# A change to a kernel

A Trainium2 kernel in raw Bass for eight cores. Each change is traced through the code before it is run; then its result is given, and at the end why.

## The inputs

From the reference program:

~~~python
D_MODEL = 2048
BATCH = 8
SEQ = 2048
DEPTH = 1
HEAD_DIM = 128
N_HEADS_SB = 8
N_HEADS_FOX = 8
D_SB = N_HEADS_SB * HEAD_DIM
D_FOX = N_HEADS_FOX * HEAD_DIM
D_FF = -(-8 * D_MODEL // (3 * 256)) * 256
Q_BLOCK = 128
RMS_EPS = 1e-6
SPLIT_SIZES = (D_SB, D_SB, D_SB, D_FOX, D_FOX, D_FOX, N_HEADS_FOX, D_MODEL, D_MODEL)
SPLIT_POINTS = (D_SB, 2 * D_SB, 3 * D_SB,
                3 * D_SB + D_FOX, 3 * D_SB + 2 * D_FOX, 3 * D_SB + 3 * D_FOX,
                3 * D_SB + 3 * D_FOX + N_HEADS_FOX,
                3 * D_SB + 3 * D_FOX + N_HEADS_FOX + D_MODEL)
D_IN = 3 * D_SB + 3 * D_FOX + N_HEADS_FOX + 2 * D_MODEL
kernel_name = "hybrid_stickbreak_forgetting_gated_block"
def setup_inputs(seed: int = 0) -> dict:
    key = jax.random.key(seed)
    ks = jax.random.split(key, 14)
    f32 = jnp.float32
    def dense(k, fan_in, fan_out):
        return jax.random.normal(k, (DEPTH, fan_in, fan_out), f32) * (fan_in ** -0.5)
    def gain(k):
        return 1.0 + 0.02 * jax.random.normal(k, (DEPTH, D_MODEL), f32)
    return {
        "x": jax.random.normal(ks[0], (BATCH, SEQ, D_MODEL), f32),
        "norm_mix_pre": gain(ks[1]),
        "norm_mix_post": gain(ks[2]),
        "w_in": dense(ks[3], D_MODEL, D_IN),
        "b_forget": 3.0 + 0.1 * jax.random.normal(ks[4], (DEPTH, N_HEADS_FOX), f32),
        "w_branch_sb": dense(ks[5], D_SB, D_MODEL),
        "w_branch_fox": dense(ks[6], D_FOX, D_MODEL),
        "w_out": dense(ks[7], D_MODEL, D_MODEL),
        "norm_ffn_pre": gain(ks[8]),
        "norm_ffn_post": gain(ks[9]),
        "w_ffn_gate": dense(ks[10], D_MODEL, D_FF),
        "w_ffn_up": dense(ks[11], D_MODEL, D_FF),
        "w_ffn_down": dense(ks[12], D_FF, D_MODEL),
    }
~~~

## The kernel

This version passes the check below. Parts that the changes do not touch are left out, as marked.

~~~python
import numpy as np
import ml_dtypes
from contextlib import ExitStack
import concourse.bass as bass
import concourse.mybir as mybir
from concourse.bass_utils import run_bass_kernel_spmd
F32 = mybir.dt.float32
BF16 = mybir.dt.bfloat16
U8 = mybir.dt.uint8
AF = mybir.ActivationFunctionType
ALU = mybir.AluOpType
AX = mybir.AxisListType
D = 2048
# ... lines 14 to 17 left out
KC = D // 128
FC = DFF // 128
NB = S // 128
TH = 1024
TB = TH // 128
EPS = 1e-6
SCALE = 128 ** -0.5
# ... lines 25 to 28 left out
M = 118.125
# ... lines 30 to 32 left out
M5, M4, M3, M1, M2, M7, M6 = range(7)
NM = FC
NQ = 7 * NM
# ... lines 36 to 62 left out
        self.before = {}
# ... lines 64 to 209 left out
def build_nc():
# ... lines 211 to 222 left out
    xn = nc.dram_tensor("x", [S, D], F32, kind="ExternalInput").ap()
    grow = nc.dram_tensor("grow", [4, 128, D], F32, kind="ExternalInput").ap()
    out = nc.dram_tensor("out", [S, D], F32, kind="ExternalOutput").ap()
    OTs = nc.dram_tensor("OTs", [HX, 128, S], BF16).ap()
    Ls = nc.dram_tensor("Ls", [NH, NB, 128], F32).ap()
    mixs = nc.dram_tensor("mixs", [S, D], F32).ap()
    hs = nc.dram_tensor("hs", [S, D], F32).ap()
    u2s = nc.dram_tensor("u2s", [S, D], BF16).ap()
    ffs = nc.dram_tensor("ffs", [S, D], F32).ap()
    with ExitStack() as top:
        top.enter_context(nc.sbuf_tensor("arena", [128, ARENA], U8))
        def at(name, kb, shape, dtype):
            return nc.alloc_sbuf_tensor_at(name, shape, dtype, offset=BASE + int(kb * 1024))
# ... lines 236 to 242 left out
        ssum = at("ssum", 3.3125, [128, 64], F32)
        rst = at("rst", 3.5625, [128, 64], F32)
# ... lines 245 to 256 left out
        eps_f = cf[:, 512:513]
        xs = [at(f"xs{i}", M + 8 * i, [128, D], F32) for i in range(NXS)]
        ut = [at(f"ut{i}", M + 40 + 4 * i, [128, D], BF16) for i in range(2)]
        g1 = at("g1", M + 48, [128, D], F32)
        sqj = at("sqj", M + 56, [128, D], BF16)
        wsx = at("wsx", M + 60, [128, KC, 128], F32)
        rs1 = at("rs1", M + 68, [128, 64], F32)
        qT = [at("qT0", 195.75, [128, S], BF16), at("qT1", M + 2, [128, S], BF16)]
        kT = [at("kT0", 199.75, [128, S], BF16), at("kT1", M + 6, [128, S], BF16)]
        V = [at("V0", 203.75, [128, NB, 128], BF16), at("V1", M + 10, [128, NB, 128], BF16)]
        Ost = [at(f"Ost{i}", M + i, [128, 512], BF16) for i in range(2)]
        WT = [at("WT0", 38.125, [128, 12, 512], BF16), at("WT1", M + 14, [128, 16, 512], BF16)]
        Pr = at("Pr", 50.125, [128, S], BF16)
        Wr = [at(f"W{i}", M + 30 + 4 * i, [128, S], BF16) for i in range(4)]
        Lhi = at("Lhi", M + 46, [128, 1024], F32)
        Llo = [at(f"Llo{i}", M + 50 + 4 * i, [128, 1024], F32) for i in range(2)]
        kp = [at(f"kp{i}", M + 58 + 8 * i, [128, S], F32) for i in range(2)]
        lg = [at(f"lg{i}", M + 58 + 8 * i, [128, S], F32) for i in range(2)]
        sgt = [at(f"sg{i}", k, [128, 512], F32) for i, k in enumerate(
            [195.75 + 2 * i for i in range(6)] + [M + k for k in (50, 52, 46, 48, 66, 68)])]
        OT = [at(f"OT{i}", M + k, [128, TH], BF16) for i, k in enumerate(
            (22, 24, 26, 28, 62, 64, 70, 72, 74, 16, 18, 20, 54, 56, 58, 60))]
        Mg = [at(f"merged{i}", M + k, [128, 4, TH], BF16) for i, k in enumerate((0, 8, 30, 38))]
        gm = [at(f"gm{i}", k, [128, D], F32) for i, k in enumerate((195.75, 86.125, M + 80, M + 56))]
        ost = [[at(f"ost{s}_{i}", k, [128, 512], F32) for i, k in enumerate(ks)] for s, ks in enumerate((
            (203.75, 205.75, M + 46, M + 48, M + 50),
            [94.125 + 2 * i for i in range(5)],
            [M + 72 + 2 * i for i in range(4)] + [4.0],
            [M + 76 + 2 * i for i in range(5)]))]
        junk = [at(f"junk{s}", k, [128, 512], BF16) for s, k in enumerate((M + 52, 104.125, 0.0, M + 86))]
        g2 = [at(f"g2_{h}", k, [128, D], F32) for h, k in enumerate((54.125, 150.125))]
        hb = [at(f"hb{h}", k, [128, D], F32) for h, k in enumerate((62.125, 158.125))]
        xb = [at(f"xb{h}", k, [128, D], F32) for h, k in enumerate((70.125, 166.125))]
        ub = [at(f"ub{h}", k, [128, D], BF16) for h, k in enumerate((70.125, 166.125))]
        st1 = [at(f"hst{h}", k, [128, 2], F32) for h, k in enumerate((78.125, 206.125))]
        u2T = at("u2T", 54.125, [128, KC, TH], BF16)
# ... lines 293 to 301 stand in the diff
                for i, k in enumerate((6.125, 14.125, 38.125))]
        comb = [at(f"comb{i}", k, [128, 8, 128], BF16) for i, k in enumerate(
            [22.125 + 2 * i for i in range(8)] + [46.125 + 2 * i for i in range(4)])]
        wl = [at(f"wl{i}", 54.125 + 4 * i if i < 8 else M + 64 + 4 * (i - 8), [128, KC, 128], BF16) for i in range(11)]
        zb = [at(f"zf{i}", 6.125 + 8 * i, [128, D], F32) for i in range(3)]
        zh = [at(f"zh{i}", 30.125 + 8 * i, [128, D], F32) for i in range(3)]
        banks = []
        pairs = []
        for i in range(4):
            t = top.enter_context(nc.psum_tensor(f"ps{i}", [128, 1024], F32))
            pairs.append(t)
            banks += [t[:, 0:512], t[:, 512:1024]]
        zp = [pairs[1], pairs[2]]
        plan = Plan()
        P = plan.pieces
        NP = plan.steps
        NSB = NP // 2
        front = front_order()
        def flat(t):
            return t[:, :, :].rearrange("p a b -> p (a b)")
        def uTs(k, a, b):
            return uTh[a // TH][:, k, a % TH:a % TH + b - a]
        items = [wqkv_t[hh // NH * 24 + j * 8 + hh % NH] for hh in range(HX) for j in (1, 0, 2)]
        items += [wg_t[c + j * KC] for c, j in GSEQ] + [wb_t[0], wb_t[1]]
        NA = len(items)
        for hf in range(2):
            for c in range(0 if hf else 3, KC + 2):
                items += [wg_t[c + j * KC] for j in range(2) if c < KC]
# ... lines 330 to 332 left out
        for hf in range(2):
# ... lines 334 to 385 left out
        for hf in range(2):
# ... lines 387 to 412 left out
        s_op, s_oe, s_oq, s_rr, s_rl = (sem(n) for n in ("out_mm", "out_copied", "out_sq", "row_sums", "row_rstd"))
# ... lines 414 to 417 left out
        s_t2 = sems("u2T_in", TB)
        s_half = [sems(f"w_half{i}_", 2) for i in range(3)]
        s_pd, s_es, s_cd, s_ca = (sem(n) for n in ("prod_mm", "ysum_done", "comb_dve", "comb_act"))
# ... lines 421 to 456 left out
        def stored(e, s, n=32):
            for k in range(NST):
                e.wait_ge(s_st[s][k], 16 * len(range(k, n, NST)))
# ... lines 460 to 472 left out
        hp0 = spread(2 * TB, KC - 3)
# ... lines 474 to 498 left out
        for hf in range(2):
# ... lines 500 to 507 left out
        for hf in range(2):
# ... lines 509 to 659 left out
        def tensor_branch(e, hf, c, j, w):
            for tc in range(2):
                if c > 0:
                    e.wait_ge(s_br, branch_n(hf, c - 1, j, tc))
                elif hf:
                    e.wait_ge(s_oq, 28 + 2 * j + tc + 1)
# ... lines 666 to 676 left out
        def tensor_mix(e, hf, jw):
# ... lines 678 to 682 left out
            for what, c, j in mix_order(hf):
# ... lines 684 to 688 left out
                else:
                    for tc in range(2):
                        if c > (0 if hf else 3):
                            e.wait_ge(s_sg, gate_n(hf, c - 1, j, tc))
                        elif hf:
                            e.wait_ge(s_oq, 24 + 2 * j + tc + 1)
# ... lines 695 to 704 left out
        def tensor_out(e, s, jw, ng, nchunks=4):
            hf = s % 2
            for n in range(nchunks):
                for g in range(ng):
# ... lines 709 to 714 left out
                    for tb in range(TB):
                        if g == 0:
                            if n:
                                e.wait_ge(s_oq, 32 * s + 8 * (n - 1) + tb + 1)
                            elif s < 2:
                                if tb == 0:
                                    e.wait_ge(s_sg, 64 * hf + 64)
                                elif tb == 4:
                                    e.wait_ge(s_br, 64 * hf + 64)
                            else:
                                e.wait_ge(s_dv, dve_n(hf, NM // 2 - 1, (V_CG, V_CG, V_WG, V_WG, V_A11, V_CU, V_WU, V_A21)[tb]))
                                if tb == 0:
                                    e.wait_ge(s_ac, act_n(hf, NM // 2 - 1, A_G11))
                        for k in range(4):
                            lhs = Mg[g][:, k, tb * 128:(tb + 1) * 128] if s < 2 else aT[:, 4 * g + k, tb * 128:(tb + 1) * 128]
                            ins = e.matmul(out=banks[tb], lhsT=lhs, rhs=w[:, k * 512:(k + 1) * 512],
                                           start=(g == 0 and k == 0), stop=(g == ng - 1 and k == 3))
                        if g == ng - 1:
                            ins.then_inc(s_op, 1)
                    if g < ng - 1:
                        ins.then_inc(s_used, 1)
                    jw += 1
            return jw
        A_S5G, A_G12, A_CPG, A_XG, A_G21, A_G11, A_S5U, A_G22, A_CPU, A_XU = range(10)
        V_DG, V_WG, V_CG, V_DU, V_A12, V_WU, V_A21, V_A11, V_CU, V_A22 = range(10)
        def act_n(hf, p, what):
            return 10 * (NM // 2 * hf + p) + what + 1
        def dve_n(hf, p, what):
            return 10 * (NM // 2 * hf + p) + what + 1
        def comb_made(e, hf, q):
# ... lines 745 to 751 stand in the diff
            if q < 12:
                w_freed(e, LAST[hf] - 5 + q // 2)
            else:
                e.wait_ge(s_pd, NQ * hf + q - 12 + 1)
        def block_in(e, hf, m, x):
            a, b = block_slot(hf, m, x)
            e.wait_ge(s_half[a][b], block_count[hf, m, x])
            return half[a][b]
        BANK = {M5: 2, M4: 3, M3: 2, M1: 0, M2: 3, M7: 0, M6: 1}
        def tensor_gateup(e, hf):
            for q in range(NQ):
                m, t = divmod(q, 7)
                p, up = divmod(m, 2)
# ... lines 765 to 771 stand in the diff
                    e.wait_ge(s_dv, dve_n(hf, p, V_DU if up else V_DG))
                elif t in (M7, M6):
                    e.wait_ge(s_ac, act_n(hf, p, A_CPU if up else A_CPG))
                elif p == 0:
                    e.wait_ge(s_oq, 32 * (hf + 1) + 24 + bank + 1)
                else:
                    e.wait_ge(s_dv, dve_n(hf, p - 1, V_A21 if up else V_WG))
                w = comb_tile(hf, q)
                for k in range(8):
                    ins = e.matmul(out=banks[bank], lhsT=w[:, k, :], rhs=YS[t][:, k, :],
                                   start=(t in (M5, M4) and k == 0), stop=(k == 7), skip_group_check=True)
                ins.then_inc(s_pd, 1)
        def tensor_last(e, jw):
            for tb in range(TB):
                e.wait_ge(s_oq, 96 + 16 + tb + 1)
                for f in range(FC):
                    if tb == 0 and f % 4 == 0:
                        w_ready(e, jw + f // 4)
                    ins = e.matmul(out=banks[tb], lhsT=aT[:, f, tb * 128:(tb + 1) * 128],
                                   rhs=flat(wl[f // 4])[:, (f % 4) * 512:(f % 4 + 1) * 512],
                                   start=(f == 0), stop=(f == FC - 1))
                ins.then_inc(s_lp, 1)
        def tensor_program(e):
            tensor_front(e)
            tensor_attention(e)
            jw = NA
            for hf in range(2):
                jw = tensor_mix(e, hf, jw)
                jw = tensor_out(e, hf, jw, 4)
# ... lines 801 to 804 left out
        def scalar_front_stat(e, i):
# ... lines 806 to 811 left out
            e.activation(out=rs1[:, 16 + i:17 + i], in_=rs1[:, i:i + 1], func=AF.Ln, scale=1.0 / D,
                         bias=eps_f).then_inc(s_stat, 1)
            e.wait_ge(s_stat, 3 * i + 2)
            e.activation(out=rs1[:, 32 + i:33 + i], in_=rs1[:, 16 + i:17 + i], func=AF.Exp,
                         scale=-0.5).then_inc(s_stat, 1)
        def scalar_front(e):
            e.wait_ge(s_warm, 1)
            e.activation(out=rs1[:, 63:64], in_=rs1[:, 63:64], func=AF.Exp, scale=-0.5)
# ... lines 820 to 828 left out
            e.activation(out=zf[:, :], in_=zf[:, :], func=AF.Exp, scale=-1.0).then_inc(s_ga, 1)
            e.wait_ge(s_ga, 1)
            e.activation(out=zf[:, :], in_=zf[:, :], func=AF.Ln, bias=ones_f[:, 0:1]).then_inc(s_ga, 1)
        def scalar_copy(e, key):
# ... lines 833 to 842 left out
            if kind == "c" and key[2] == 1:
                e.wait_ge(s_gd, 5)
                e.activation(out=za[:, :], in_=bt[:, 0:128], func=AF.Copy, scale=1.0).then_inc(s_ev, 1)
            elif kind == "c":
                e.activation(out=mx[:, 0:1], in_=bt[:, 127:128], func=AF.Copy, scale=1.0).then_inc(s_ev, 1)
            elif kind == "k":
                e.activation(out=kT[hx % 2][:, key[2] * 512:(key[2] + 1) * 512], in_=bt, func=AF.Copy,
                             scale=1.0).then_inc(s_ev, 1)
            elif kind == "q":
                e.activation(out=qT[hx % 2][:, key[2] * 512:(key[2] + 1) * 512], in_=bt, func=AF.Copy,
                             scale=SCALE).then_inc(s_ev, 1)
            elif kind == "v":
                e.activation(out=V[hx % 2][:, 4 * key[2]:4 * key[2] + 4, :].rearrange("p a b -> p (a b)"), in_=bt,
                             func=AF.Copy, scale=1.0).then_inc(s_ev, 1)
# ... lines 857 to 873 left out
        def scalar_norm(e, hx, i):
# ... lines 875 to 878 left out
            e.activation(out=Wr[row % 4][:, 0:n], in_=Wr[row % 4][:, 0:n], func=AF.Copy, scale=rc).then_inc(s_wn, 1)
        def scalar_attention(e):
            for g in range(NP):
# ... lines 882 to 885 left out
                if hx < NH:
# ... lines 887 to 889 left out
                    e.activation(out=kp[row % 2][:, a:b], in_=t[:, 0:b - a], func=AF.Sigmoid,
                                 scale=-1.0).then_inc(s_kp, 1)
# ... lines 892 to 899 left out
                if last:
# ... lines 901 to 903 left out
                    e.activation(out=Wr[row % 4][:, 0:n], in_=lg[p][:, 0:n], func=AF.Exp,
                                 bias=mx[:, p * 8 + 2:p * 8 + 3], accum_out=mx[:, p * 8 + 3:p * 8 + 4]).then_inc(s_ex, 1)
# ... lines 906 to 911 left out
        def scalar_mix(e, hf):
# ... lines 913 to 916 left out
            for c in range(0 if hf else 3, KC):
                for j in range(2):
                    for tc in range(2):
# ... lines 920 to 922 left out
                        elif c == 0 and j == 0 and tc == 0:
                            e.wait_ge(s_oe, 32)
                            stored(e, 0)
                        e.activation(out=sgt[(4 * c + 2 * j + tc) % 12][:, :], in_=banks[2 * j + tc],
                                     func=AF.Sigmoid).then_inc(s_sg, 1)
                if hf == 1 and c >= 2:
                    scalar_hpass(e, 0, hp0[c - 2])
            if hf == 1:
                for c in range(KC - 2, KC):
                    scalar_hpass(e, 0, hp0[c])
        def scalar_hpass(e, hf, which):
            for n in which:
                if n % 2:
                    scalar_hsum(e, hf, n // 2)
                    scalar_hroot(e, hf, n // 2)
        def scalar_hsum(e, hf, tb):
            k = hf * TB + tb
            e.wait_ge(s_h1, k + 1)
            e.activation(out=ub[hf][:, :], in_=hb[hf][:, :], func=AF.Square,
                         accum_out=st1[hf][:, 0:1]).then_inc(s_hq, 1)
        def scalar_hroot(e, hf, tb):
            k = hf * TB + tb
            e.wait_ge(s_hq, k + 1)
            if tb:
                e.wait_ge(s_h2, k)
            e.activation(out=st1[hf][:, 1:2], in_=st1[hf][:, 0:1], func=AF.Ln, scale=1.0 / D,
                         bias=eps_f).then_inc(s_hr, 1)
            e.wait_ge(s_hr, 2 * k + 1)
            e.activation(out=st1[hf][:, 1:2], in_=st1[hf][:, 1:2], func=AF.Exp, scale=-0.5).then_inc(s_hr, 1)
# ... lines 952 to 959 stand in the diff
                    if s or k:
                        e.wait_ge(s_oq, 32 * s + k)
                    if k == 0 and s:
                        e.wait_ge(s_rr, s)
                    if k == 0 and s >= 2:
# ... lines 965 to 977 stand in the diff
                return
            src = block_in(e, hf, m, 22 if t == M4 else 11)
            comb_free(e, hf, q)
            e.activation(out=flat(comb_tile(hf, q)), in_=flat(src), func=AF.Copy).then_inc(s_ca, 1)
        g11, g12, g21, x22, y22, s5 = (t[:, :] for t in tmp)
        def scalar_evac(e, hf, q):
            m, t = divmod(q, 7)
            p, up = divmod(m, 2)
            bank = banks[4 * up + BANK[t]]
            if t == M5:
                e.wait_ge(s_pd, NQ * hf + q + 1)
                if up:
# ... lines 990 to 998 stand in the diff
                    e.activation(out=x22, in_=x22, func=AF.Silu).then_inc(s_ac, 1)
            elif t == M1:
                e.wait_ge(s_pd, NQ * hf + q + 1)
                if p:
                    e.wait_ge(s_dv, dve_n(hf, p - 1, V_CU if up else V_CG))
                else:
                    e.wait_ge(s_oq, 32 * (hf + 1) + 24 + 4 * up + 2)
                e.activation(out=banks[4 * up + 1], in_=bank, func=AF.Copy).then_inc(s_ac, 1)
                return
            elif t == M2:
# ... lines 1009 to 1014 stand in the diff
                if p:
                    e.wait_ge(s_dv, dve_n(hf, p - 1, {M3: V_A12, M2: V_A21, M7: V_A11}[t]))
                e.activation(out={M3: g12, M2: g21, M7: g11}[t], in_=bank, func=AF.Silu).then_inc(s_ac, 1)
        def scalar_gateup(e, hf):
            for q in range(NQ):
# ... lines 1020 to 1027 stand in the diff
                elif hf == 0 and tb < TB and q % 28 == 26:
                    scalar_hroot(e, 1, tb)
            scalar_evac(e, hf, NQ - 1)
        def scalar_last(e):
            for tb in range(TB):
                e.wait_ge(s_lp, tb + 1)
                e.wait_ge(*((s_lq, tb) if tb else (s_oq, 120)))
                e.activation(out=junk[3][:, :], in_=banks[tb], func=AF.Square,
                             accum_out=ssum[:, tb * 4 + 3:tb * 4 + 4]).then_inc(s_lq, 1)
                e.wait_ge(s_ls, tb + 1)
                e.activation(out=rst[:, 49:50], in_=rst[:, 48:49], func=AF.Ln, scale=1.0 / D,
                             bias=eps_f).then_inc(s_lr, 1)
                e.wait_ge(s_lr, 2 * tb + 1)
                e.activation(out=rst[:, 49:50], in_=rst[:, 49:50], func=AF.Exp, scale=-0.5).then_inc(s_lr, 1)
                last_store(e, tb, 1)
        def last_store(e, tb, q):
            qs = slice(q * 1024, (q + 1) * 1024)
            t_ = TB + tb
            e.wait_ge(s_ld, 2 * tb + q + 1)
            e.dma_start(out=out[t_ * 128:(t_ + 1) * 128, qs], in_=zb[tb % 3][:, qs]).then_inc(s_lo[q][tb % 3], 16)
        def scalar_program(e):
            scalar_front(e)
            scalar_attention(e)
            for hf in range(2):
                scalar_mix(e, hf)
                scalar_out(e, hf)
            for hf in range(2):
                scalar_gateup(e, hf)
                scalar_out(e, 2 + hf, 4 - hf)
            scalar_last(e)
        def vector_cast(e, j):
# ... lines 1059 to 1061 left out
            elif j >= NL:
                if j == NL:
                    e.wait_ge(s_pd, 2 * NQ)
            elif j >= JF[0] and (j - JF[0]) % 44 < 6:
                hf, n = divmod(j - JF[0], 44)
                e.wait_ge(s_pd, NQ * hf + NQ - 12 + 2 * n + 2)
# ... lines 1068 to 1083 left out
        def vector_front(e):
# ... lines 1085 to 1110 left out
            e.tensor_tensor(out=zf[:, :], in0=banks[4][:, 0:128], in1=bfg[:, :], op=ALU.add).then_inc(s_gd, 1)
# ... lines 1112 to 1119 left out
            e.tensor_tensor(out=zf[:, :], in0=zf[:, :], in1=za[:, :], op=ALU.add).then_inc(s_gd, 1)
# ... lines 1121 to 1126 left out
        def vector_products(e, its):
            for it in its:
                if it[1] == "c" and it[2] == 3:
                    copied(e, (1, "c", 2))
                    e.tensor_scalar(out=cumL[:, :], in0=za[:, :], scalar1=mx[:, 0:1], scalar2=None,
                                    op0=ALU.add).then_inc(s_cum, 1)
# ... lines 1133 to 1135 left out
        def vector_attention(e):
            vector_products(e, [it for it in plan.first if it[0] != "z"])
            for g in range(NP):
# ... lines 1139 to 1155 left out
                else:
# ... lines 1157 to 1166 left out
                    e.tensor_tensor(out=lg[p][:, a:b], in0=zp[g % 2][:, 0:b - a], in1=(Lhi if a else Llo[h % 2])[:, 0:b - a],
                                    op=ALU.add).then_inc(s_lg, 1)
                    if last:
                        e.wait_ge(s_lg, g - NSB + 1)
                        e.tensor_reduce(out=mx[:, p * 8 + 2:p * 8 + 3], in_=lg[p][:, 0:n], axis=AX.X, op=ALU.max,
# ... lines 1172 to 1200 left out
                    for j in range(2):
                        vector_branch(e, hf, c, j)
                    if hf == 1:
                        vector_hpass(e, 0, hp0[c])
            return jw
        def vector_hpass(e, hf, which):
            for n in which:
                if n % 2 == 0:
                    continue
                vector_h(e, hf, n // 2)
                vector_u2(e, hf, n // 2)
        def vector_h(e, hf, tb):
            k = hf * TB + tb
            e.wait_ge(s_rl, 2 * hf + 2)
            e.wait_ge(s_hb, 16 * (k + 1))
            e.wait_ge(s_xb, 16 * (k + 1))
            e.scalar_tensor_tensor(out=hb[hf][:, :], in0=hb[hf][:, :], scalar=rst[:, 8 * hf + tb:8 * hf + tb + 1],
                                   in1=xb[hf][:, :], op0=ALU.mult, op1=ALU.add).then_inc(s_h1, 1)
        def vector_u2(e, hf, tb):
            k = hf * TB + tb
            e.wait_ge(s_g2[hf], 16)
            e.wait_ge(s_hr, 2 * k + 2)
            e.scalar_tensor_tensor(out=ub[hf][:, :], in0=hb[hf][:, :], scalar=st1[hf][:, 1:2], in1=g2[hf][:, :],
                                   op0=ALU.mult, op1=ALU.mult).then_inc(s_h2, 1)
        def vector_out(e, s, jw, ng, nchunks=4):
            for n in range(nchunks):
                for g in range(ng):
                    jw = vector_uses(e, jw)
# ... lines 1229 to 1238 stand in the diff
                            e.wait_ge(s_gm[s], 16)
                        e.wait_ge(s_op, 32 * s + k + 1)
                        if k >= NST:
                            e.wait_ge(s_st[s][k % NST], 16 * (k // NST))
                        elif s == 0 and k == 0:
                            e.wait_ge(s_mg, 32)
                        elif s >= 2 and k == 0:
# ... lines 1246 to 1260 stand in the diff
                    for tb in range(TB):
                        e.wait_ge(s_t2[tb], 16 * (hf + 1))
# ... lines 1263 to 1275 stand in the diff
            if t in (M4, M3):
                return
            xa, xb_, op = {M1: (11, 22, ALU.add), M5: (11, 12, ALU.add), M6: (21, 11, ALU.subtract),
                           M7: (12, 22, ALU.subtract), M2: (21, 22, ALU.add)}[t]
            a, b = block_in(e, hf, m, xa), block_in(e, hf, m, xb_)
            comb_free(e, hf, q)
            e.tensor_tensor(out=flat(comb_tile(hf, q)), in0=flat(a), in1=flat(b), op=op).then_inc(s_cd, 1)
        def vector_evac(e, hf, q):
            m, t = divmod(q, 7)
            p, up = divmod(m, 2)
            ba, bb, bc, bd = banks[4 * up:4 * up + 4]
            xx = y22 if up else x22
            if t in (M5, M1, M2) or t == M3 and not up:
                return
            e.wait_ge(s_pd, NQ * hf + q + 1)
            if t == M4:
                e.wait_ge(s_ac, act_n(hf, p, A_S5U if up else A_S5G))
                if p == 0:
                    e.wait_ge(s_oq, 32 * (hf + 1) + 24 + 4 * up + 1)
                elif up:
                    e.wait_ge(s_dv, dve_n(hf, p - 1, V_A11))
                e.tensor_tensor(out=ba, in0=bd, in1=s5, op=ALU.subtract).then_inc(s_dv, 1)
            elif t == M3:
                if p == 0 and hf == 0:
                    stored(e, 1)
                    e.wait_ge(s_oq, 64)
                elif p == 0:
                    e.wait_ge(s_op, 96)
                elif p in (16, 18):
                    vector_tail_free(e, hf, p)
                e.tensor_tensor(out=aT[:, 2 * p, 512:1024], in0=bc, in1=g12, op=ALU.mult).then_inc(s_dv, 1)
            elif t == M7:
                e.wait_ge(s_ac, act_n(hf, p, A_XU if up else A_G21))
                e.tensor_tensor(out=xx, in0=bc, in1=xx, op=ALU.subtract).then_inc(s_dv, 1)
                if up:
                    e.tensor_tensor(out=aT[:, 2 * p + 1, 0:512], in0=bd, in1=g21, op=ALU.mult).then_inc(s_dv, 1)
                    e.tensor_tensor(out=aT[:, 2 * p, 0:512], in0=ba, in1=g11, op=ALU.mult).then_inc(s_dv, 1)
            elif t == M6:
                e.wait_ge(s_dv, dve_n(hf, p, V_WU if up else V_WG))
                e.tensor_tensor(out=xx, in0=bb, in1=xx, op=ALU.add).then_inc(s_dv, 1)
                if up:
                    e.wait_ge(s_ac, act_n(hf, p, A_G22))
                    e.wait_ge(s_dv, dve_n(hf, p, V_CU))
                    e.tensor_tensor(out=aT[:, 2 * p + 1, 512:1024], in0=xx, in1=x22, op=ALU.mult).then_inc(s_dv, 1)
        def vector_tail_free(e, hf, p):
            if hf == 0:
                e.wait_ge(s_h2, 2 * TB)
                if p == 18:
                    e.wait_ge(s_hs, 16 * 2 * TB)
                    e.wait_ge(s_u2, 16 * 2 * TB)
            elif p == 18:
                e.wait_ge(s_fo, 16 * TB)
        def vector_gateup(e, hf):
            for q in range(NQ):
                if q:
                    vector_evac(e, hf, q - 1)
                if q + LEAD < NQ:
# ... lines 1333 to 1338 stand in the diff
                elif 1 <= tb <= TB and hf == 0 and q % 28 == 3:
                    vector_u2(e, 1, tb - 1)
                elif tb < TB and hf == 1 and q % 28 == 17:
                    e.wait_ge(s_fi, 16 * (tb + 1))
                    e.wait_ge(s_fh, 16 * (tb + 1))
                    e.wait_ge(s_rl, 6)
                    e.scalar_tensor_tensor(out=fb0[:, :], in0=fb0[:, :], scalar=rst[:, 16 + tb:17 + tb], in1=fh0[:, :],
                                           op0=ALU.mult, op1=ALU.add).then_inc(s_fd, 1)
            vector_evac(e, hf, NQ - 1)
        def vector_last(e):
            for tb in range(TB):
                f_, h_ = zb[tb % 3], zh[tb % 3]
                e.wait_ge(s_lq, tb + 1)
                if tb >= 3:
                    e.wait_ge(s_lo[1][tb % 3], 16 * (tb // 3))
                e.tensor_tensor(out=f_[:, 1536:2048], in0=banks[tb], in1=gm[3][:, 1536:2048], op=ALU.mult).then_inc(s_lm, 1)
                if tb:
                    e.wait_ge(s_lr, 2 * tb)
                e.tensor_reduce(out=rst[:, 48:49], in_=ssum[:, tb * 4:tb * 4 + 4], axis=AX.X, op=ALU.add).then_inc(s_ls, 1)
                e.wait_ge(s_lr, 2 * tb + 2)
                e.wait_ge(s_zb[tb % 3], 16 * (tb // 3 + 1))
                e.wait_ge(s_zh[tb % 3], 16 * (tb // 3 + 1))
                e.wait_ge(s_lm, tb + 1)
                for q in range(2):
                    qs = slice(q * 1024, (q + 1) * 1024)
                    e.scalar_tensor_tensor(out=f_[:, qs], in0=f_[:, qs], scalar=rst[:, 49:50], in1=h_[:, qs],
                                           op0=ALU.mult, op1=ALU.add).then_inc(s_ld, 1)
        def vector_program(e):
# ... lines 1367 to 1442 left out
        def pool_merge(e, hf, c):
            for tc in range(2):
                e.wait_ge(s_br, branch_n(hf, c, 1, tc))
                t0, t1 = (sgt[(4 * c + 2 * j + tc) % 12] for j in range(2))
                e.tensor_tensor(out=Mg[c // 4][:, c % 4, tc * 512:(tc + 1) * 512], in0=t0[:, :], in1=t1[:, :],
                                op=ALU.add).then_inc(s_mg, 1)
# ... lines 1449 to 1475 left out
        def pool_hload(e, hf, tb):
            k = hf * TB + tb
            rows = slice(k * 128, (k + 1) * 128)
            if tb == 0:
                stored(e, hf)
# ... lines 1481 to 1485 left out
        def pool_hstore(e, hf, tb):
            k = hf * TB + tb
            e.wait_ge(s_h1, k + 1)
            e.dma_start(out=hs[k * 128:(k + 1) * 128, :], in_=hb[hf][:, :]).then_inc(s_hs, 16)
        def pool_u2store(e, hf, tb):
            k = hf * TB + tb
            e.wait_ge(s_h2, k + 1)
            e.dma_start(out=u2s[k * 128:(k + 1) * 128, :], in_=ub[hf][:, :]).then_inc(s_u2, 16)
        def pool_out(e, s, dram, nchunks=4):
# ... lines 1495 to 1502 left out
            for n in range(nchunks):
                for tb in range(TB):
                    k = 8 * n + tb
                    t_ = hf * TB + tb
# ... lines 1507 to 1509 left out
        def pool_gateup(e, hf):
            if hf == 0:
                stored(e, 1)
                e.wait_ge(s_oq, 64)
                e.dma_start(out=g2[1][:, :], in_=grow[2]).then_inc(s_g2[1], 16)
            for tb in range(TB):
# ... lines 1516 to 1521 left out
                if tb == 0:
                    stored(e, 2)
                    e.wait_ge(s_oq, 96)
# ... lines 1525 to 1530 left out
        def pool_last(e):
            for tb in range(TB):
                t_ = TB + tb
                rows = slice(t_ * 128, (t_ + 1) * 128)
                if tb == 0:
                    w_freed(e, NL - 1)
                    e.wait_ge(s_cast, cast_count(NW - 1))
                    stored(e, 3, 24)
# ... lines 1539 to 1580 left out
            if hx < NH:
                e.wait_ge(s_wp, row + 1)
            else:
                e.wait_ge(s_wn, row - NP_ROWS + 1)
            if c + 2 < 4:
                e.wait_ge(s_pv, plan.pv_count[hx, c + 2])
            elif hx:
                e.wait_ge(s_pv, plan.pv_count[hx - 1, c - 2])
            e.dma_start_transpose(out=WT[c % 2][:, 0:i + 1, r * 128:(r + 1) * 128],
                                  in_=Wr[row % 4][:, 0:(i + 1) * 128]).then_inc(s_wt[row % 4], 16)
        def sync_attention(e):
            for g in range(NP):
                hx, i, a, b, last = P[g]
                if hx < NH:
                    if last:
                        sync_turn(e, hx, i)
                else:
                    for q in plan.late_rows(g):
                        sync_turn(e, *q)
            for q in plan.late_rows(NP):
                sync_turn(e, *q)
        def sync_block(e, hf, n):
            m, x = block_order[n]
            k = NM * hf + m
            if n < 6:
                if n % 2 == 0:
                    e.wait_ge(s_cast, cast_count(LAST[hf] - 2 + n // 2))
            elif x == 22:
# ... lines 1609 to 1619 stand in the diff
            e.dma_start(out=flat(half[a][b]), in_=src[:, 8 * (x % 10 - 1):8 * (x % 10), :].rearrange("p a b -> p (a b)")
                        ).then_inc(s_half[a][b], 16)
        def sync_load(e, j):
            if j >= JF[0] and (j - JF[0]) % 44 < 3:
                hf, n = divmod(j - JF[0], 44)
                e.wait_ge(s_cd, 5 * NM * (hf + 1) - (5, 1, 0)[n])
                e.wait_ge(s_ca, 2 * NM * (hf + 1) - (2, 0, 0)[n])
            elif j >= NA + 3:
                e.wait_ge(s_cast, cast_count(j - 3))
            else:
                e.wait_ge(s_cast, cast_count(NA - 1))
            w_load(e, j, s_wc[stage_n(j)], 16)
        def sync_uses(e, jw):
            for j in loads[jw]:
                sync_load(e, j)
            return jw + 1
        def sync_u2T(e, hf, tb):
            t_ = hf * TB + tb
            if hf == 0:
                e.wait_ge(s_u2, 16 * TB)
                e.wait_ge(s_hs, 16 * TB)
            else:
                e.wait_ge(s_pd, NQ)
                e.wait_ge(s_u2, 16 * 2 * TB)
            e.dma_start_transpose(out=u2T[:, :, tb * 128:(tb + 1) * 128],
                                  in_=u2s[t_ * 128:(t_ + 1) * 128, :]).then_inc(s_t2[tb], 16)
        def sync_program(e):
            sync_front(e)
            sync_attention(e)
            jw = NA
            for j in range(NA + 2, NA + 7):
                sync_load(e, j)
            for hf in range(2):
                for _ in mix_order(hf):
                    jw = sync_uses(e, jw)
                for n in range(4):
                    for g in range(4):
                        if 0 <= jw - (LAST[0] - 6) < 3:
                            sync_block(e, 0, 2 * (jw - LAST[0] + 6))
                            sync_block(e, 0, 2 * (jw - LAST[0] + 6) + 1)
                        jw = sync_uses(e, jw)
                        if hf == 1 and 4 * n + g in TURNS:
                            sync_u2T(e, 0, TURNS.index(4 * n + g))
            for hf in range(2):
                for n in range(6, len(block_order)):
                    sync_block(e, hf, n)
                for j in range(JF[hf], JF[hf] + 7):
                    sync_load(e, j)
                for n in range(4 - hf):
                    for g in range(11):
                        if hf == 0 and 0 <= jw - (LAST[1] - 6) < 3:
                            sync_block(e, 1, 2 * (jw - LAST[1] + 6))
                            sync_block(e, 1, 2 * (jw - LAST[1] + 6) + 1)
                        jw = sync_uses(e, jw)
                        if hf == 0 and n >= 1 and g in (2, 5, 8) and (n - 1) * 3 + g // 3 < TB:
                            sync_u2T(e, 1, (n - 1) * 3 + g // 3)
            for j in range(jw, NW):
                jw = sync_uses(e, j)
            for tb in range(TB):
                last_store(e, tb, 0)
            e.wait_ge(s_fo, 16 * TB)
            for q in range(2):
                for k in range(3):
                    e.wait_ge(s_lo[q][k], 16 * len(range(k, TB, 3)))
        with nc.Block() as block:
            @block.sync
            def _(e):
                sync_program(e)
            @block.tensor
            def _(e):
                tensor_program(e)
            @block.scalar
            def _(e):
                scalar_program(e)
            @block.vector
            def _(e):
                vector_program(e)
            @block.gpsimd
            def _(e):
                pool_program(e)
    return nc
def _consts():
    j = np.arange(128)[:, None]
    s = np.arange(128)[None, :]
    cb = np.concatenate([
        np.where(s >= j, -1e30, 0.0),
        np.where(s > j, -1e30, 0.0),
        np.eye(128),
    ], axis=1).astype(ml_dtypes.bfloat16)
    before = (j // NB == s // NB) & (j % NB < s % NB)
    cfm = np.concatenate([(j <= s).astype(np.float32), np.ones((128, 128), np.float32),
                          before.astype(np.float32), np.eye(128, dtype=np.float32),
                          np.full((128, 1), EPS, np.float32)], axis=1)
    return np.ascontiguousarray(cb), np.ascontiguousarray(cfm)
def make_in_maps(inputs, cores):
# ... lines 1715 to 1729 left out
    wb = np.concatenate([tiles(np.asarray(inputs["w_branch_sb"], np.float32)[0]),
                         tiles(np.asarray(inputs["w_branch_fox"], np.float32)[0])], axis=2)
    shared = {
# ... lines 1733 to 1740 left out
        "grow": np.ascontiguousarray(np.broadcast_to(g[0:4, None, :], (4, 128, D))),
# ... lines 1742 to 1756 left out
~~~

## The check

Each version is built for the chip and then run in the instruction-level simulator with its race detector on. The run must end, and the outputs must be finite and agree with the reference within bounds. A version can fail by a data race, a semaphore race, a deadlock, NaN or inf, wrong values, a read of memory that it has not written, or a refusal by the build. The simulator fills memory that was never written with NaN and refuses most reads of bytes that still belong to an earlier tile.

## Change 1, to the kernel above

~~~diff
--- before.py
+++ after.py
@@ -293,9 +293,9 @@
         aT = at("aT", 86.125, [128, FC, TH], BF16)
         fb0 = at("fb", 158.125, [128, D], F32)
         fh0 = at("fhb", 166.125, [128, D], F32)
-        E2, E3, E1 = (at(f"ysum{i}", M + 56 + 8 * i, [128, 8, 512], BF16) for i in range(3))
+        E2, E4, E1 = (at(f"ysum{i}", M + 56 + 8 * i, [128, 8, 512], BF16) for i in range(3))
         Y11, Y12, Y21, Y22 = (u2T[:, 8 * a:8 * a + 8, 512 * b:512 * b + 512] for a in range(2) for b in range(2))
-        YS = {M1: E1[:, :, :], M5: Y22, M4: E2[:, :, :], M6: E3[:, :, :], M7: Y21, M3: Y12, M2: Y11}
+        YS = {M1: E1[:, :, :], M5: Y22, M4: E2[:, :, :], M6: Y12, M7: Y21, M3: E4[:, :, :], M2: Y11}
         tmp = [at(f"tmp{i}", k, [128, 512], F32) for i, k in enumerate(
             (198.125, 200.125, 202.125, 204.125, 4.0, 0.0))]
         half = [[at(f"wsh{i}_{h}", k + 4 * h, [128, 8, 128], F32) for h in range(2)]
@@ -745,7 +745,7 @@
             m, t = divmod(q, 7)
             n = NM * hf + m
             if t in (M4, M3):
-                e.wait_ge(s_ca, 2 * n + (t == M3) + 1)
+                e.wait_ge(s_ca, 2 * n + (t == M4) + 1)
             else:
                 e.wait_ge(s_cd, 5 * n + (M5, M1, M2, M7, M6).index(t) + 1)
         def comb_free(e, hf, q):
@@ -765,7 +765,7 @@
                 bank = 4 * up + BANK[t]
                 comb_made(e, hf, q)
                 if m == 0 and t in (M4, M3, M1, M7, M6):
-                    e.wait_ge(s_es, 5 * hf + {M4: 1, M6: 2, M3: 3, M1: 4, M7: 5}[t])
+                    e.wait_ge(s_es, 5 * hf + {M4: 1, M3: 2, M7: 3, M6: 4, M1: 5}[t])
                 if t == M3:
                     e.wait_ge(s_ac, act_n(hf, p, A_S5U if up else A_S5G))
                 elif t in (M1, M2):
@@ -952,8 +952,8 @@
         def scalar_out(e, s, nchunks=4):
             for n in range(nchunks):
                 if s in (1, 2) and n == 3:
+                    scalar_comb(e, s - 1, 2)
                     scalar_comb(e, s - 1, 1)
-                    scalar_comb(e, s - 1, 2)
                 for tb in range(TB):
                     k = 8 * n + tb
                     e.wait_ge(s_oe, 32 * s + k + 1)
@@ -965,13 +965,15 @@
                         e.wait_ge(s_dv, dve_n(s - 2, NM // 2 - 1, V_A22))
                     e.activation(out=junk[s][:, :], in_=banks[tb], func=AF.Square,
                                  accum_out=ssum[:, tb * 4 + n:tb * 4 + n + 1]).then_inc(s_oq, 1)
-            if nchunks == 4:
-                c0 = (0, 8, 16)[s]
-                e.wait_ge(s_rr, s + 1)
-                e.activation(out=rst[:, c0:c0 + 8], in_=rst[:, 56:64], func=AF.Ln, scale=1.0 / D,
-                             bias=eps_f).then_inc(s_rl, 1)
-                e.wait_ge(s_rl, 2 * s + 1)
-                e.activation(out=rst[:, c0:c0 + 8], in_=rst[:, c0:c0 + 8], func=AF.Exp, scale=-0.5).then_inc(s_rl, 1)
+            if s == 0:
+                scalar_rows(e, 0)
+        def scalar_rows(e, s):
+            c0 = (0, 8, 16)[s]
+            e.wait_ge(s_rr, s + 1)
+            e.activation(out=rst[:, c0:c0 + 8], in_=rst[:, 56:64], func=AF.Ln, scale=1.0 / D,
+                         bias=eps_f).then_inc(s_rl, 1)
+            e.wait_ge(s_rl, 2 * s + 1)
+            e.activation(out=rst[:, c0:c0 + 8], in_=rst[:, c0:c0 + 8], func=AF.Exp, scale=-0.5).then_inc(s_rl, 1)
         def scalar_comb(e, hf, q):
             m, t = divmod(q, 7)
             if t not in (M4, M3):
@@ -990,9 +992,6 @@
                     e.wait_ge(s_dv, dve_n(hf, p, V_DG))
                 elif p:
                     e.wait_ge(s_dv, dve_n(hf, p - 1, V_DU))
-                elif hf:
-                    stored(e, 2)
-                    e.wait_ge(s_oq, 96)
                 e.activation(out=s5, in_=bank, func=AF.Copy).then_inc(s_ac, 1)
                 if up:
                     e.wait_ge(s_dv, dve_n(hf, p, V_CG))
@@ -1009,6 +1008,8 @@
                 e.wait_ge(s_pd, NQ * hf + q + 1)
                 if p:
                     e.wait_ge(s_dv, dve_n(hf, p - 1, V_A22))
+                elif hf and up:
+                    stored(e, 2)
                 e.activation(out=y22 if up else x22, in_=bank, func=AF.Copy).then_inc(s_ac, 1)
             if not up and t in (M3, M2, M7):
                 e.wait_ge(s_pd, NQ * hf + q + 1)
@@ -1020,8 +1021,11 @@
                 if q:
                     scalar_evac(e, hf, q - 1)
                 if q % 7 == 2 and q + 7 < NQ:
-                    scalar_comb(e, hf, q + 6)
                     scalar_comb(e, hf, q + 7)
+                elif q % 7 == 4 and q + 4 < NQ:
+                    scalar_comb(e, hf, q + 4)
+                if q == 6:
+                    scalar_rows(e, hf + 1)
                 tb = q // 28
                 if hf == 0 and tb < TB and q % 28 == 23:
                     scalar_hsum(e, 1, tb)
@@ -1229,10 +1233,12 @@
                     if s in (1, 2) and jw > LAST[s - 1] - 3:
                         for q in range(2):
                             vector_comb(e, s - 1, 2 * (jw - LAST[s - 1] + 2) + q)
+                    if n == 3 and s == 1 and g < 3:
+                        vector_sums(e, 0, 2 * g, min(2 * g + 2, 5))
+                    elif n == 3 and s == 2 and g < 4:
+                        vector_sums(e, 1, g, g + 1)
                     if g < ng - 1:
                         continue
-                    if n == 3 and s in (1, 2):
-                        vector_sums(e, s - 1, 0, 3)
                     for tb in range(TB):
                         k = 8 * n + tb
                         if k == 0:
@@ -1246,15 +1252,15 @@
                             e.wait_ge(s_dv, dve_n(s - 2, NM // 2 - 1, V_A22))
                         e.tensor_tensor(out=ost[s][k % NST][:, :], in0=banks[tb], in1=gm[s][:, n * 512:(n + 1) * 512],
                                         op=ALU.mult).then_inc(s_oe, 1)
-            if nchunks == 4:
-                e.wait_ge(s_oq, 32 * s + 32)
-                if s:
-                    e.wait_ge(s_rl, 2 * s)
-                e.tensor_reduce(out=rst[:, 56:64], in_=ssum[:, 0:32].rearrange("p (a b) -> p a b", b=4), axis=AX.X,
-                                op=ALU.add).then_inc(s_rr, 1)
-            if s in (1, 2):
-                vector_sums(e, s - 1, 3, 5)
+            if s == 0:
+                vector_rows(e, 0)
             return jw
+        def vector_rows(e, s):
+            e.wait_ge(s_oq, 32 * s + 32)
+            if s:
+                e.wait_ge(s_rl, 2 * s)
+            e.tensor_reduce(out=rst[:, 56:64], in_=ssum[:, 0:32].rearrange("p (a b) -> p a b", b=4), axis=AX.X,
+                            op=ALU.add).then_inc(s_rr, 1)
         def vector_sums(e, hf, first, end):
             for n in range(first, end):
                 if n == 0:
@@ -1263,13 +1269,13 @@
                     e.wait_ge(s_mg, 64)
                     if hf:
                         e.wait_ge(s_pd, NQ)
-                elif n == 3 and hf:
+                elif n == 4 and hf:
                     stored(e, 2)
-                if n in (2, 4):
-                    e.wait_ge(s_es, 5 * hf + n)
-                o, a, b, op = ((E2[:, :, :], Y21, Y11, ALU.subtract), (E3[:, :, :], Y11, Y12, ALU.add),
-                               (Y12, Y12, Y22, ALU.subtract), (E1[:, :, :], Y11, Y22, ALU.add),
-                               (Y21, Y21, Y22, ALU.add))[n]
+                if n in (2, 3):
+                    e.wait_ge(s_es, 5 * hf + n - 1)
+                o, a, b, op = ((E2[:, :, :], Y21, Y11, ALU.subtract), (E4[:, :, :], Y12, Y22, ALU.subtract),
+                               (Y21, Y21, Y22, ALU.add), (Y12, Y11, Y12, ALU.add),
+                               (E1[:, :, :], Y11, Y22, ALU.add))[n]
                 e.tensor_tensor(out=o, in0=a, in1=b, op=op).then_inc(s_es, 1)
         def vector_comb(e, hf, q):
             m, t = divmod(q, 7)
@@ -1333,6 +1339,10 @@
                     vector_comb(e, hf, q + LEAD)
                 elif q % 2 == 0:
                     vector_cast(e, JF[hf] + (q - NQ + LEAD) // 2)
+                if q == 1 and hf:
+                    vector_sums(e, 1, 4, 5)
+                elif q == 5:
+                    vector_rows(e, hf + 1)
                 tb = q // 28
                 if tb < TB and hf == 0 and q % 28 == 17:
                     vector_h(e, 1, tb)
@@ -1609,11 +1619,11 @@
                 e.wait_ge(s_cd, 5 * (k - 1) + 4)
             elif x == 21:
                 e.wait_ge(s_cd, 5 * (k - 1) + 4)
-                e.wait_ge(s_ca, 2 * (k - 1) + 1)
+                e.wait_ge(s_ca, 2 * (k - 1) + 2)
             else:
                 e.wait_ge(s_cd, 5 * (k - 2) + 5)
                 if x == 11:
-                    e.wait_ge(s_ca, 2 * (k - 2) + 2)
+                    e.wait_ge(s_ca, 2 * (k - 2) + 1)
             p, up = divmod(m, 2)
             src = (wfu_t if up else wfg_t)[2 * p + x // 20]
             a, b = block_slot(hf, m, x)
~~~

### Trace

1. The diff, hunk by hunk.
- Buffers: the M+64 slot becomes E4. YS maps M3 to E4 and M6 to Y12.
- comb_made: on s_ca, M3 is count 1 and M4 is count 2 of each m.
- tensor_gateup: s_es thresholds are M4 1, M3 2, M7 3, M6 4, M1 5.
- scalar_out: comb 2 now precedes comb 1. The row statistics become scalar_rows, called here only for s=0.
- scalar_evac M5: `stored(e, 2)` and `e.wait_ge(s_oq, 96)` are removed. M2 gains `stored(e, 2)` for up.
- scalar_gateup: M3 comb at q%7==2, M4 comb at q%7==4, rows at q==6.
- vector_out: the sums move to the early g of n=3. The rows are split off.
- vector_sums: new order, and stored(2) moves to n==4.
- vector_gateup: sum 4 at q==1 (hf=1), rows at q==5.
- sync_block: the s_ca offsets are swapped.

2. Is the algebra kept? The sums are E2=Y21-Y11 (1), E4=Y12-Y22 (2), Y21+=Y22 (3), Y12=Y11+Y12 (4), E1=Y11+Y22 (5). The block operands are M7 = 12-22 with Y21, M6 = 21-11 with Y12, M3 = 11 with E4, M4 = 22 with E2. These are the right Strassen pairs. The in-place Y21 waits s_es 5hf+1, so E2 has read it. The in-place Y12 waits 5hf+2, so E4 has read it. The tensor thresholds match this order. Closed.

3. Do the s_ca counts agree? Before the loop the order is comb(2), comb(1), that is M3 then M4. At q=2 comes comb(9), M3 of m=1; at q=4 comes comb(8), M4 of m=1. At the last m (NQ=308), q=303 gives 310 and q=305 gives 309, both skipped. Counts 2n+1 for M3 and 2n+2 for M4 agree with comb_made. Block 21 waits 2(k-1)+2, the M4 copy of 22. Block 11 waits 2(k-2)+1, the M3 copy of 11. Closed.

4. Do the moved rows deadlock? vector_rows at q=5 waits s_oq 32s+32, which scalar_out has already raised. scalar_rows at q=6 waits s_rr from that. The first use of s_rl 4 is vector_h at q=17. The ssum rewrite at s=2 waits s_rr 2. Closed.

5. Is s5 safe at hf=1? s5 lies at 0.0 KiB, as does junk[2]. The 96th Square writes junk[2]. The old scalar_out(2) waited s_rr 3, which followed s_oq 96, and the removed wait repeated it. Now the first M5 evac waits only s_pd 309, and the tensor engine there waited s_oq 64+24+3=91. No printed semaphore confirms the last junk write before s5 is written. ScalarE is strict FIFO, so this is a same-engine write-after-write only; it remains a possible fault, reached after s=2 ends.

6. Does the early sum for s=1 have its inputs? At n=3, g=0, vector_sums(0,0,2) waits for all eight s_t2 at 16. These transposes are issued at TURNS, whose values are left out. Undecided here.

7. Does the early sum for s=2 have its inputs? At n=3, g=0 the call is vector_sums(1,0,1). Its n==0 branch runs `for tb in range(TB): e.wait_ge(s_t2[tb], 16 * (hf + 1))`, so all eight must reach 32. On sync, sync_u2T(1, tb) is issued with `n >= 1 and g in (2, 5, 8)` and tb=(n-1)*3+g//3. Hence n=1 gives tb 0,1,2; n=2 gives 3,4,5; n=3 gives tb 6 at g=2 and tb 7 at g=5. So VectorE at use 33 of 44 stands until sync gets past use 38.

8. Can sync reach n=3, g=5 without VectorE? Before it, sync runs sync_uses for g=0..5, and each load waits `s_cast, cast_count(j - 3)`. It also runs sync_block(1, 0) when jw = LAST[1]-6. That block waits `cast_count(LAST[hf] - 2 + n // 2)`, the cast of item LAST-2. Casts are VectorE instructions, made in vector_uses. Taking LAST as the last of the 44 items, which fits the combs at jw > LAST-3, the block falls at g=4, before the tb 7 transpose at g=5.

9. Has VectorE cast item LAST-2 by g=0, where jw is LAST-10? The body of vector_uses is left out, but printed lines bound it. The combs span q=0..7 before the loop, so LEAD is 8. vector_gateup then casts for even q of the last 8 trips, which is items 0..3 of the stage. That is a lead of about four. The `< 6` case in vector_cast and comb_free's LAST-5+q//2 show six weight slots. With lead four, VectorE at use 33 has cast item 37, while the block needs item 41. Even a lead of six reaches only 39.

10. The loads show the same cycle. Seven items are preloaded, so use 34 would load item 41, waiting on the cast of item 38, which VectorE makes at use 34. VectorE is held at use 33 by s_t2[6] and s_t2[7], and sync is held before it issues them. In the earlier version the sums sat at g=10, after all casts that sync needed. No other engine issues these transposes or these casts, and TensorE running ahead supplies neither.

11. Other moves. Sum 4 at hf=1 waits stored(2) before E1 overwrites ost[2] at M+72, and y22 at 4.0 waits the same in M2. Both close. The E4 slot M+64 is free of ost[2].

12. Weighing. The step 5 overlap comes after s=2 and is only possible. The cycle of steps 7 to 10 comes earlier, in the fourth chunk of s=2, and holds on any schedule as far as the printed counts fix the cast lead. The forecast is that VectorE waits for transposes sync cannot issue, and the run stops in deadlock.

Verdict before the run: it deadlocks (chance of passing: 10 in 100).

### Result

The version deadlocked.

~~~text
DeadlockException: Deadlock detected!
simulate(): machine quiescent with 5 timeline(s) still parked — deadlock:
  Core 0: DVE waits for SP, SP waits for DVE.
  Core 0: DVE is stuck at I-36240 (EventSemaphore): u2T_in6 (Sem216) is 16 and must be >= 32. SP I-1823 (DmaTransposeAnt, kernel.py:1654) would add 16, but comes 6 instructions after I-1817, where SP is stuck.
  Core 0: SP is stuck at I-1817 (EventSemaphore, just before kernel.py:430): cast_done (Sem121) is 211 and must be >= 212. DVE I-36247 (TensorCopy, kernel.py:1079) would add 1, but comes 7 instructions after I-36240, where DVE is stuck; 49 more instructions would add to it.
  Core 0: PL is stuck at I-38903 (EventSemaphore, just before kernel.py:1518): out_copied (Sem172) is 88 and must be >= 89. DVE I-36294 (TensorTensor, kernel.py:1253) would add 1, but comes 54 instructions after I-36240, where DVE is stuck; 31 more instructions would add to it.
  Core 0: ACT is stuck at I-30248 (EventSemaphore, just before kernel.py:983): w_half1_0 (Sem220) is 352 and must be >= 368. SP I-1827 (DMACopy, kernel.py:1630) would add 16, but comes 10 instructions after I-1817, where SP is stuck; 21 more instructions would add to it.
  Core 0: PE is stuck at I-21515 (EventSemaphore, just before kernel.py:730): cast_done (Sem121) is 211 and must be >= 212. DVE I-36247 (TensorCopy, kernel.py:1079) would add 1, but comes 7 instructions after I-36240, where DVE is stuck; 49 more instructions would add to it.
~~~

## Trying a fix

Steps 7 to 10: DVE waits for `u2T_in6` at 32; SP, before that transpose, waits for `cast_done` 212, a later DVE cast. Sums must start after cast LAST-1, likely at g=5; g=6 keeps one use spare. Step 5's removed `s_oq` 96 wait is restored.

~~~diff
--- before.py
+++ after.py
@@ -993,4 +993,6 @@
                 elif p:
                     e.wait_ge(s_dv, dve_n(hf, p - 1, V_DU))
+                elif hf:
+                    e.wait_ge(s_oq, 96)
                 e.activation(out=s5, in_=bank, func=AF.Copy).then_inc(s_ac, 1)
                 if up:
@@ -1236,6 +1238,6 @@
                     if n == 3 and s == 1 and g < 3:
                         vector_sums(e, 0, 2 * g, min(2 * g + 2, 5))
-                    elif n == 3 and s == 2 and g < 4:
-                        vector_sums(e, 1, g, g + 1)
+                    elif n == 3 and s == 2 and 6 <= g < 10:
+                        vector_sums(e, 1, g - 6, g - 5)
                     if g < ng - 1:
                         continue
~~~

With a cast lead of four, VectorE at g=6 has cast the last item, so SP passes its loads and blocks and issues transpose 7 at g=5. Sums 0 to 3 keep their order and sum 4 stays in gate-up. The restored wait counts Squares already issued, so it cannot block. The remaining risk is a race that the deadlock hid in the second half, around the moved row statistics, `E1` or left-out lines. Chance of passing: 84 in 100.

The patched version passed the check.

The run confirms that the transposes finish with the four sums at g=6 to 9; the patched version was not run on a chip. The patch cures the cycle; it gives up the starts at g=0 to 3 and takes back the removal of the `s_oq` wait. The lead, and so g=5 as earliest start, rests on the left-out `vector_uses`. The transpose turns in `sync_program` are another place where a mend could be made. No run tested the `e.wait_ge(s_oq, 96)` alone, so its need is not proven.

## Why change 1 failed

Each engine runs its list in order. A wait may therefore stand only where the engine that feeds it can get there without work listed after the wait. Here `e.wait_ge(s_t2[tb], 16 * (hf + 1))` for every tb came ahead of casts that SP needed first. Before the change, the sums ran at the chunk's last g, after those casts. The code's own waits form the cycle, so a chip would hang too.

The trace in hindsight. The forecast was right. Steps 7 to 10 decided it, and the message names the same pair, with `u2T_in6` first.

Step 9's "LEAD is 8" fits the printed code if `vector_uses` returns jw + 1, as `sync_uses` does: after the last use jw is LAST+1, so `jw > LAST[s - 1] - 3` holds for the last four g, and two combs per g give q=0 to 7. Its "lead of about four" leaned on the left-out body of `vector_uses`, and the message bears it out. Beyond the missing cast, 49 more instructions would add to `cast_done`; at one count per item these are items 39 to 43, the 33 of the second half and the 11 of `wl`. So the missing cast is item 38, and DVE at use 33 has cast item 37. Step 10's load count rested on the left-out `loads`; the message agrees, since the load that waits for the cast of item 38 is that of item 41. SP stops at that load, before it reaches the block of steps 8 and 9.

Step 6 rested on left-out TURNS; the run passed s=1, so it did not stop there. Step 5's overlap on s5 was not reached in the failing run. The patched version restores `e.wait_ge(s_oq, 96)` there; whether the detector would have reported its absence stays open.

To carry over. When a wait moves earlier in one engine's list, find where the other engine issues what it waits for, and check that nothing before that point needs work this engine does after the wait.
